# A change to a kernel

A Trainium2 kernel in raw Bass. Each change is traced through the code before it is run; then its result is given, and at the end why.

## The inputs

From the reference program:

~~~python
D_MODEL = 1024
BATCH = 1
SEQ = 256
DEPTH = 2
D_MIX = D_MODEL
GROUP_W = D_MIX // 4
HEAD_DIM = 64
GLA_HEADS = GROUP_W // HEAD_DIM
GLA_GATE_RANK = 16
GLA_GATE_NORMALIZER = 16.0
GLA_CHUNK = 64
FOX_HEADS = GROUP_W // HEAD_DIM
FOX_BLOCK = 128
SSM_HEADS = GROUP_W // HEAD_DIM
SSM_HEAD_DIM = HEAD_DIM
SSM_GROUPS = 2
SSM_STATE = 128
SSM_CONV = 4
SSM_CHUNK = 128
SSM_XBC = GROUP_W + 2 * SSM_GROUPS * SSM_STATE
SC_GROUPS = 4
SC_CONV = 3
D_FF = 2816
EPS = 1e-6
GLA_COLS = 4 * GROUP_W + GLA_GATE_RANK
FOX_COLS = 3 * GROUP_W + FOX_HEADS
SSM_COLS = GROUP_W + SSM_XBC + SSM_HEADS
SC_COLS = 3 * GROUP_W
IN_COLS = GLA_COLS + FOX_COLS + SSM_COLS + SC_COLS
NSA_HEADS = 8
NSA_KV_HEADS = 2
NSA_GROUP = NSA_HEADS // NSA_KV_HEADS
MOBA_HEADS = 8
MIX_WIDTH = (NSA_HEADS + MOBA_HEADS) * HEAD_DIM
ROT_DIM = HEAD_DIM // 4
ROPE_THETA = 500000.0
CMP_LEN = 32
CMP_STRIDE = 16
CMP_HIDDEN = 256
SLC_BLOCK = 64
SLC_TOPN = 16
WINDOW = 512
MOBA_BLOCK = 256
MOBA_TOPK = 3
def setup_inputs(seed=0):
    out = dict(first_inputs(seed))
    for name, value in second_inputs(seed + 1).items():
        if name != "x":
            out[name + "_2"] = value
    return out
def setup_inputs(seed=0):
    import zlib
    import numpy as np
    out = dict(_drawn_inputs(seed))
    spreads = {}
    factors = {'ffn1_norm': 3.231,
     'gla_b_gate': 3.86,
     'gla_norm': 8.0,
     'fox_b_forget': 2.673,
     'fox_q_norm': 6.02,
     'fox_k_norm': 7.46,
     'fox_out_norm': 4.628,
     'ssm_conv_b': 3.214,
     'ssm_norm': 4.972,
     'sc_out_norm': 5.037,
     'ffn2_norm': 5.89,
     'norm_ffn1_2': 8.0,
     'norm_mix_2': 8.0,
     'pos_ck_2': 8.0,
     'pos_cv_2': 18.985,
     'norm_ffn2_2': 8.0,
     'norm_final_2': 7.847}
    for name, (base, spread) in spreads.items():
        noise = np.random.default_rng([zlib.crc32(name.encode()), seed]).standard_normal(out[name].shape)
        drawn = base * np.exp(spread * noise) if base else spread * noise
        out[name] = jnp.asarray(drawn.astype(out[name].dtype))
    for name, factor in factors.items():
        out[name] = (out[name] * factor).astype(out[name].dtype)
    return out
~~~

## The kernel

This version passes the check below. Parts that the changes do not touch are left out, as marked.

~~~python
from contextlib import ExitStack
import numpy as np
import concourse.bass as bass
from concourse import mybir
F32 = mybir.dt.float32
F32R = mybir.dt.float32r
I32 = mybir.dt.int32
ALU = mybir.AluOpType
ACT = mybir.ActivationFunctionType
AX = mybir.AxisListType.X
P = 128
SEQ, D, FF, DEPTH = 256, 1024, 2816, 2
NT = SEQ // P
KD = D // P
# ... lines 15 to 18 left out
SLOT = 1024
RING = 6
AHEAD = 4
STEPS = FF // P
FFN_SLOTS = 3 * STEPS
CHUNKS1 = 30
WO_SLOTS = KD
# ... lines 26 to 30 left out
MIX2 = CHUNKS + WO_SLOTS
LAYER1 = 2 * FFN_SLOTS + MIX1
LAYER2 = 2 * FFN_SLOTS + MIX2
N_SLOTS = DEPTH * (LAYER1 + LAYER2)
NCMP = 15
# ... lines 36 to 41 stand in the diff
    assert c != NO_SLOT
    return c - (c > NO_SLOT)
IP_BANK1 = [6, 5, 4, 7] + [6 - m % 2 for m in range(4, CHUNKS1 // 2)]
SCORED1, TURNED1 = {21: 0, 22: 1}, {22: 0, 23: 1}
# ... lines 46 to 51 left out
GAIN_AT = {"gla": 0, "fox": 2, "ssd": 4, "sc": 6}
# ... lines 53 to 83 left out
    at, out = 0, {}
# ... lines 85 to 88 left out
CON, CON_W = columns([("ident", P), ("negq", P), ("negT", P), ("glam", P), ("greset", 2 * SEQ),
# ... lines 90 to 96 left out
    def add(self, name, bank, by_slot=None, times=1):
# ... lines 98 to 108 left out
    for T in range(NT):
        for half in range(2):
# ... lines 111 to 113 left out
    for T in range(NT):
        for half in range(2):
# ... lines 116 to 133 left out
        for name, bank in AFTER1.get(c, ()):
# ... lines 135 to 159 left out
        for at, name, bank in ((HID0_TURNED, ("hidT", 0), 7), (KC_DONE, "kc", 7), (CMP_SCORED, "cmp_st", 7), (CMP_BACK, "cmp_s", 2),
                               (CMP_TURNED, "cmp_pt", 2), (HID1_TURNED, ("hidT", 1), 1), (VC_DONE, "vc", 0),
                               (CMP_WEIGHED, ("cmp_o", 0), 2), (CMP_WEIGHED, ("cmp_o", 1), 3)):
# ... lines 163 to 171 left out
class Layer:
# ... lines 173 to 178 left out
        self.deep = l + blk * DEPTH
# ... lines 180 to 184 left out
    def bank(self, name):
        b, k, _, _ = self.turns.of[name]
        return b, self.l * self.turns.count[b] + (self.blk * DEPTH * TURNS1.count[b] + k)
    def fulls(self, name):
        b, _, k, _ = self.turns.of[name]
# ... lines 190 to 194 left out
    def splits(self, n):
        return self.split0 + n - sum(whole <= n for whole in self.whole) + 1 + RING
    def before(self, n):
        p = self.pos[n] - RING
# ... lines 199 to 205 stand in the diff
        def sem(name):
            return ctx.enter_context(nc.semaphore(name))
        raw = sb("raw", [P, RING, SLOT])
        whi = sb("whi", [P, RING, SLOT], F32R)
        wlo = sb("wlo", [P, RING, SLOT], F32R)
        x = sb("x", [P, NT, D])
        xs = sb("xs", [P, NT, D])
        turned = sb("turned", [P, KD, 2, SEQ], F32R)
        thi, tlo = turned[:, :, 0, :], turned[:, :, 1, :]
        gain = sb("gain", [P, 3 * KD])
        ones = sb("ones", [P, P])
# ... lines 217 to 220 left out
        con = sb("con", [P, CON_W])
# ... lines 222 to 226 left out
        stat = sb("stat", [P, 256])
        mix = sb("mix", [P, MIX_W])
        kept = mix[:, 0:4 * SEQ].rearrange("p (s c n) -> p s c n", s=2, c=2)
        twin = [ctx.enter_context(nc.psum_tensor(f"twin{b}", [P, 1024], F32)) for b in range(4)]
        tiles = [twin[s][:].rearrange("p (c n) -> p c n", c=2) for s in range(2)]
        bank = [twin[b // 2][:, (b % 2) * 512:(b % 2 + 1) * 512] for b in range(8)]
# ... lines 233 to 241 left out
        def carve(fields):
            part, at = {}, 0
# ... lines 244 to 250 left out
            return part
# ... lines 252 to 260 left out
            ("vsw", 512), ("mv", 1024), ("gate", 64), ("hidT", 512), ("hid", 128),
            ("hu", 128), ("hk", 64), ("hv", 128), ("hvr", 256), ("kc", 32), ("vcd", 512), ("cs", 256), ("cpT", 256),
            ("P", 2304), ("pt", 1536), ("nm", 8), ("rowsum", 8), ("fac", 8),
            ("cmx", 16), ("cfac", 16)])
        def m1(name, width):
# ... lines 266 to 272 stand in the diff
        hi_done = sem("hi_done")
        split_done = sem("split_done")
        slot_used = sem("slot_used")
        bank_full = [sem(f"bank_full{b}") for b in range(8)]
        bank_read = [sem(f"bank_read{b}") for b in range(8)]
        sq_done = sem("sq_done")
        ones_set = sem("ones_set")
        thi_done = sem("thi_done")
        lower_done, summed, rooted_done = sem("lower_done"), sem("summed"), sem("rooted_done")
        sg_done = sem("sg_done")
        hf_done = sem("hf_done")
        hhi_done = sem("hhi_done")
        act_own, dve_own = sem("act_own"), sem("dve_own")
        sm_max = sem("sm_max")
        events = {}
        def ev(name):
            if name not in events:
                events[name] = sem(name)
            return events[name]
        def wait_full(eng, L, name):
            b, _, _, by_slot = L.turns.of[name]
            if by_slot is None:
                eng.wait_ge(bank_full[b], L.fulls(name) + 1)
            else:
                eng.wait_ge(slot_used, L.slot0 + (by_slot + 1 + RING))
        def wait_drained(eng, L, name):
            b, k = L.bank(name)
            eng.wait_ge(bank_read[b], k + 2)
        def claim(pe, L, name):
            b, k = L.bank(name)
            pe.wait_ge(bank_read[b], k + 1)
            return bank[b]
        def updated(eng, L, w, T, half):
            if w == 0:
                b, k = L.bank(("R", 0) if (T, half) == (NT - 1, 1) else ("acc", 0, T, half))
                eng.wait_ge(bank_read[b], k + 1)
# ... lines 309 to 314 left out
        def early_ready(eng, L, w, j):
            if w == 1:
                eng.wait_ge(ev("early_lower"), 4 * L.deep + j + 1)
            else:
                wait_drained(eng, L, ("norm", w, j))
        def gain_of(L, w, k):
            return gain[:, w * KD + k:w * KD + k + 1]
# ... lines 322 to 326 left out
        def full(L, name, ins):
            ins.then_inc(bank_full[L.bank(name)[0]], 1)
        def drained(L, name, ins):
            ins.then_inc(bank_read[L.bank(name)[0]], 1)
# ... lines 331 to 358 left out
        layers = [Layer(l, blk) for blk in range(2) for l in range(DEPTH)]
# ... lines 360 to 362 left out
        def _(sp):
            def snap(value):
                return value if isinstance(value, int) else sp.snap(value)
            def load(L, n, i=0):
# ... lines 367 to 369 left out
                if last in L.whole:
                    free = snap(L.slot0 + (last + 1 + RING))
                    sp.wait_ge(slot_used, free)
                else:
                    free = snap(L.splits(last) + RING * i)
                    sp.wait_ge(split_done, free)
                sp.dma_start(raw[:, place, :], w_d[bass.ds(slot, 1)].rearrange("a p n -> (a p) n")).then_inc(s_raw[place], 16)
            def layer(l, blk):
                L = Layer(l, blk)
                mixer = MIX2 if blk else MIX1
                begun = L.deep == 0
# ... lines 381 to 392 stand in the diff
                row = snap(l + 0)
                done = snap(L.slot0 + RING)
                sp.wait_ge(slot_used, done)
                src, width = (par2_d, PAR2_W) if blk else (par1_d, PAR1_W)
                sp.dma_start(par[:, 0:width], src[bass.ds(row, 1)].rearrange("a p n -> (a p) n")).then_inc(s_par, 16)
                for n in range(FFN_SLOTS, FFN_SLOTS + mixer):
                    load(L, n)
                with sp.Fori(0, FFN_SLOTS // RING) as i:
                    for n in range(RING):
                        load(L, FFN_SLOTS + mixer + n, i)
                if L.deep == 2 * DEPTH - 1:
                    mixed = snap(L.slot0 + FFN_SLOTS + mixer + RING)
                    sp.wait_ge(slot_used, mixed)
                    sp.dma_start(last_gain, last_gain_d).then_inc(s_par, 16)
                row = snap(L.deep + 1)
                b, k = L.bank(("norm", 2, KD // 2 - 1))
                used = snap(k + 2)
                sp.wait_ge(bank_read[b], used)
                sp.dma_start(gain[:], gain_d[bass.ds(row, 1)].rearrange("a p n -> (a p) n")).then_inc(s_gain, 16)
# ... lines 412 to 416 left out
            sp.wait_ge(ev("first_ready"), 2)
            sp.dma_start(out_d[:, 0, :], xs[:, 0, :]).then_inc(s_out, 16)
            sp.wait_ge(ev("left_ready"), 1)
            sp.dma_start(out_d[:, NT - 1, 0:LEFT], xs[:, NT - 1, 0:LEFT]).then_inc(s_out, 16)
            sp.wait_ge(s_out, 3 * 16)
            sp.wait_ge(s_gain, 16 * (2 * DEPTH + 1))
            for place in range(RING):
                sp.wait_ge(s_raw[place], 16 * last_uses(place))
        @block.gpsimd
        def _(pool):
            def split_lo(L, n, i=0):
                place, _ = L.raw_use(n)
# ... lines 429 to 440 stand in the diff
                        split_lo(L, n, i + begun)
                for n in range(FFN_SLOTS, FFN_SLOTS + mixer):
                    if n not in L.whole:
                        split_lo(L, n)
# ... lines 445 to 447 left out
            power, v = stat[:, 16:17], stat[:, 24:24 + NT]
            pool.wait_ge(sq_done, 2 * DEPTH * 6 * NT)
            nc.gpsimd.memset(power, -0.5).then_inc(ev("power_set"), 1)
            pool.wait_ge(ev("power_set"), 1)
            for T in range(NT):
                pool.wait_ge(sq_done, 2 * DEPTH * 6 * NT + 2 * T + 2)
                nc.gpsimd.tensor_scalar(v[:, T:T + 1], stat[:, P + T:P + T + 1], stat[:, P + NT + T:P + NT + T + 1], EPS, ALU.add, ALU.add).then_inc(ev("last_mean"), 1)
                pool.wait_ge(ev("last_mean"), T + 1)
                nc.gpsimd.tensor_tensor(stat[:, T:T + 1], v[:, T:T + 1], power, ALU.pow).then_inc(ev("last_root"), 1)
        @block.tensor
        def _(pe):
            def wait_slot(L, n, i=0):
                pe.wait_ge(split_done, L.splits(n) + RING * i)
# ... lines 461 to 475 left out
            def fm_tile(L, n, out, i=0, w=0, ready=None, midway=None, wide=False):
# ... lines 477 to 480 left out
                fm_part(L, n, out, range(KD // 2, KD), w, False, True, ready, wide).then_inc(slot_used, 1)
            def head(L, w, n, first, second, wide=False):
                ready = lambda j: early_ready(pe, L, w, j)
                low, high = range(KD // 2), range(KD // 2, KD)
                wait_slot(L, n)
                fm_part(L, n, first, low, w, True, False, ready, wide)
                x_turned(L, w, 1)
                wait_slot(L, n + 1)
                fm_part(L, n + 1, second, low, w, wide, False, None, wide)
                fm_part(L, n, first, high, w, False, True, ready, wide).then_inc(slot_used, 1)
                fm_part(L, n + 1, second, high, w, False, True, None, wide).then_inc(slot_used, 1)
            def root_spread(L, w, name):
                out = claim(pe, L, name)
                pe.wait_ge(ev("root_ready"), 3 * L.deep + w + 1)
                for T in range(NT):
                    mm = pe.transpose(out[:, T * P:(T + 1) * P], stat[:, T:T + 1].to_broadcast([P, P]), ident)
                full(L, name, mm)
            def tm_half(L, n, out, T):
# ... lines 499 to 501 left out
                for k in range(KD):
# ... lines 503 to 509 left out
                    if T == NT - 1 and k % 4 == 3:
                        mm.then_inc(slot_used, 1)
# ... lines 512 to 533 left out
            def acc_slot(L, n, ahi, alo, acc, first=False, i=0, midway=None):
# ... lines 535 to 540 left out
                mm.then_inc(slot_used, 1)
            def tail(L, slots, acc, next_norm):
                last = slots[-1][0]
                for half in range(2):
                    for n, ahi, alo, inputs_ready in slots:
# ... lines 546 to 550 left out
                        if half == 1:
                            mm.then_inc(slot_used, 1)
                            if n == slots[0][0]:
                                x_turned(*next_norm, 0)
            def last_tail(L, slots, acc):
# ... lines 556 to 560 left out
                        acc_part(L, n, ahi, alo, acc, half, 0, False, n == last)
                for half in range(2):
                    for n, ahi, alo, _ in slots:
                        mm = acc_part(L, n, ahi, alo, acc, half, NT - 1, False, n == last)
# ... lines 565 to 583 stand in the diff
                accs = lambda T, half: ("acc", f, T, half)
                def gate_up(n, s, turn, i=0, midway=None, wide=True):
                    b, k = L.bank(("up", f, s))
                    pe.wait_ge(bank_read[b], k + turn + 1)
                    fm_tile(L, base + n, bank[2 * s], i, 2 * f, midway=midway, wide=wide)
                    fm_tile(L, base + n + 1, bank[2 * s + 1], i, 2 * f, wide=wide)
                def h_ready(step, i=0):
                    b, k = L.bank(("up", f, step % 2))
                    pe.wait_ge(bank_read[b], k + step // 2 + 2 + i)
                def down(n, step, i=0, first=False):
# ... lines 594 to 601 stand in the diff
                    down(7, 1, i)
                    gate_up(8, 1, i + 1, i)
                    down(10, 2, i)
                gate_up(FFN_SLOTS - 7, 0, STEPS // 2 - 1)
                gate_up(FFN_SLOTS - 5, 1, STEPS // 2 - 1, wide=False)
                slots = []
                for n, step, c in ((FFN_SLOTS - 3, STEPS - 3, SEQ), (FFN_SLOTS - 2, STEPS - 2, 0), (FFN_SLOTS - 1, STEPS - 1, 2 * SEQ)):
                    made = lambda step=step: h_ready(step)
                    slots.append((base + n, hhi[:, c:c + SEQ], hlo[:, c:c + SEQ], made))
# ... lines 611 to 614 left out
            def mask_scores(out, mask):
                ends = bass.AP(out.tensor, out.offset, [out.ap[0], (2 * P, 2), (1, P)])
                pe.matmul(ends, identR[:], mask.unsqueeze(1).to_broadcast([P, 2, P]), start=True, stop=False, skip_group_check=True)
            half_rows = lambda h: slice(HD * h, HD * h + HD)
# ... lines 619 to 637 left out
            def early_tile(L, c, n, out):
                if c in (2, 3):
                    fm_tile(L, n, out, w=1, midway=(lambda: root_spread(L, 1, ("R", "mix"))) if c == 2 else None)
                else:
                    fm_tile(L, n, out, ready=(lambda j: wait_drained(pe, L, ("norm", 1, j))) if c == 4 else None)
            def first_mixer(L):
# ... lines 644 to 653 left out
                def gate_logits():
                    out = claim(pe, L, "gla_z")
                    pe.wait_ge(s_par, 16 * L.deep + 16)
# ... lines 657 to 699 left out
                def state_outputs():
# ... lines 701 to 707 left out
                    for t in range(2):
                        c = t * SEQ
                        for e in range(2):
                            h = 2 * t + e
                            pe.matmul(out[half_rows(e), c:c + SEQ], xd[:, h * HD:(h + 1) * HD], Mt[:, h * 384:h * 384 + SEQ], start=(t == 0), stop=False,
                                      skip_group_check=True)
# ... lines 714 to 870 left out
            def second_mixer(L):
# ... lines 872 to 894 left out
                def compress(c, s, n, out):
# ... lines 896 to 899 left out
                    for k in range(4):
                        step = 4 * s + k
                        at, wide = (c * NCT + step) * 2 * NCMP, 32 if step < NCT - 1 else 2 * NCMP
# ... lines 903 to 930 left out
                def weighted(p):
# ... lines 932 to 936 left out
                    turned = lambda h: m2("pt", 1536)[:, (p % 2 * 2 + h) * 384:(p % 2 * 2 + h + 1) * 384]
# ... lines 938 to 954 left out
                def compressed_scores():
# ... lines 956 to 959 left out
                    for r in range(4):
                        mm = pe.matmul(out[32 * r:32 * r + 32, 0:SEQ], m2("kc", 32), qraw[:, r * SEQ:(r + 1) * SEQ], start=True, stop=True,
                                       skip_group_check=True)
# ... lines 963 to 995 left out
                for c in range(2, MIX2):
# ... lines 997 to 1006 left out
                    else:
                        n = c - CHUNKS
                        k = (n + 4) % KD
                        if n < 4:
                            wait_drained(pe, L, sums_of(8 + n))
                            acc_slot(L, FFN_SLOTS + c, early[1][:, n, 0, :], early[1][:, n, 1, :], wo, n == 0,
                                     midway=(lambda: hidden_turned(1)) if c == HID1_TURNED else None)
                        elif n < KD - 2:
                            if n == 4:
                                wait_drained(pe, L, ("cmp_o", 0))
                            acc_slot(L, FFN_SLOTS + c, thi[:, k, :], tlo[:, k, :], wo)
                        elif n == KD - 2:
                            made = lambda: wait_drained(pe, L, ("cmp_o", 1))
                            tail(L, [(FFN_SLOTS + c + t, thi[:, k + t, :], tlo[:, k + t, :], made) for t in range(2)], wo, (L, 2))
                    if c == HID0_TURNED:
                        hidden_turned(0)
                    if c == KC_DONE:
                        pe.wait_ge(s_par, 16 * L.deep + 16)
# ... lines 1025 to 1028 left out
                        scores_back()
                    if c == CMP_TURNED:
                        compressed_turned()
                    if c == VC_DONE:
                        compressed_values()
# ... lines 1034 to 1042 stand in the diff
                ffn(L, 1, (behind[at], 0) if at in behind else None)
        @block.scalar
        def _(act):
            def split_hi(L, n, i=0):
                place, uses = L.raw_use(n)
                act.wait_ge(s_raw[place], 16 * uses + 16 * i + 16)
                act.wait_ge(slot_used, L.slot0 + (L.before(n) + 1 + RING) + RING * i)
                cols = split_columns(L, n)
                nc.scalar.copy(whi[:, place, cols], raw[:, place, cols]).then_inc(hi_done, 1)
            def squares(L, w, half):
                for T in range(NT):
                    updated(act, L, w, T, half)
                    h = slice(half * 512, half * 512 + 512)
                    c = P + NT * half + T
                    nc.scalar.activation(xs[:, T, h], x[:, T, h], ACT.Square, scale=D ** -0.5,
                                     accum_out=stat[:, c:c + 1]).then_inc(sq_done, 1)
            def upper_x(L, w, half):
                for j in (2 * half, 2 * half + 1):
                    wait_full(act, L, ("norm", w, j))
                    for c in range(2):
                        k = 2 * j + c
                        nc.scalar.activation(turned_x(w, k)[:, 0, :], psum(L, ("norm", w, j))[:, c * SEQ:(c + 1) * SEQ], ACT.Copy,
                                             scale=gain_of(L, w, k)).then_inc(thi_done, 1)
# ... lines 1066 to 1068 left out
            def norm(L, w, soon):
                if w == 0:
                    act.wait_ge(s_gain, 16 * L.deep + 16)
                upper_x(L, w, 0)
                for n in soon[0:1]:
                    split_hi(L, n)
                squares(L, w, 0)
                for n in soon[1:2]:
                    split_hi(L, n)
                upper_x(L, w, 1)
                squares(L, w, 1)
# ... lines 1080 to 1087 stand in the diff
                    act.wait_ge(ev("rescaled"), 4 * L.deep + j + 1)
                    nc.scalar.copy(thi[:, 2 * j:2 * j + 2, :], psum(L, ("norm", 1, j))[:].rearrange("p (k n) -> p k n", k=2)).then_inc(ev("upper_again"), 1)
                    if j != 2:
                        split_hi(L, FFN_SLOTS + AHEAD + 1 + min(j, 2))
            def ffn(L, f, last=False):
                base = f * (FFN_SLOTS + (MIX2 if L.blk else MIX1))
                steps0 = (2 * L.deep + f) * STEPS
                def lower_kept(s, j, up, i=0):
                    act.wait_ge(slot_used, L.slot0 + (base + up + 1 + RING) + RING * i)
                    nc.scalar.copy(kept[:, s], tiles[s][:, :, SEQ:2 * SEQ]).then_inc(lower_done, 1)
                def step(s, j, between, behind, i=0, at=None):
# ... lines 1099 to 1101 left out
                    for n in between:
                        split_hi(L, base + n, i)
# ... lines 1104 to 1121 left out
            def first_mixer(L, own):
# ... lines 1123 to 1131 left out
                def with_squares(name, copy, square, done, source, scale=1.0):
                    wait_full(act, L, name)
                    nc.scalar.activation(square, source, ACT.Square).then_inc(done, 1)
                    drained(L, name, nc.scalar.activation(copy, source, ACT.Copy, scale=scale))
# ... lines 1136 to 1146 left out
                def upper(b, i, dst):
                    act.wait_ge(ev(f"{b}_scaled"), L.one)
                    nc.scalar.copy(dst, psum(L, f"{b}_r")[:].rearrange("p (t n) -> p t n", t=2)).then_inc(thi_done, 1)
                act.wait_ge(s_par, 16 * L.deep + 16)
                normalised(L)
                for c in range(STAGES1):
# ... lines 1153 to 1210 left out
                    if c == 30:
                        wait_drained(act, L, ("ip", DB))
                        nc.scalar.activation(m1("sq", 1024)[:, 512:1024], m1("dy", 512), ACT.Square).then_inc(ev("sc_squares"), 1)
# ... lines 1214 to 1217 left out
            def second_mixer(L, own):
# ... lines 1219 to 1222 left out
                def taken(m):
# ... lines 1224 to 1235 left out
                    elif m in (GATES, VSW):
                        T = int(m == VSW)
                        nc.scalar.activation(m2("gate", 64)[:, T * 32:T * 32 + 24], out[:, GW:GATED], ACT.Exp, scale=-1.0).then_inc(ev("gates_exp"), 1)
# ... lines 1239 to 1241 left out
                def pair_exps(p):
                    act.wait_ge(sm_max, DEPTH * 2 + L.l * PAIRS + (p + 1))
                    for h in range(2):
                        S = psum(L, ("s", p, h))
                        pr = probs_of(p, h)
                        for T, cols in ((0, slice(0, P)), (1, slice(P, 3 * P))):
                            f = p % 2 * 4 + T * 2 + h
                            ins = nc.scalar.activation(pr[:, cols], S[:, cols], ACT.Exp, bias=m2("nm", 8)[:, f:f + 1],
                                                       accum_out=m2("rowsum", 8)[:, f:f + 1])
# ... lines 1251 to 1259 left out
                def sums_kept(p):
# ... lines 1261 to 1264 left out
                    else:
                        nc.scalar.copy(early[1][:, p - 8, 0, :], source).then_inc(thi_done, 1)
                def upper(at, source):
                    nc.scalar.copy(thi[:, at:at + 2, :], source.rearrange("p (k n) -> p k n", k=2)).then_inc(ev("y_upper"), 1)
                def hidden_exp(c):
                    act.wait_ge(ev(f"gelu_in{c}"), L.one)
                    part = lambda ap: ap.rearrange("p (t n) -> p t n", n=32)[:, :, 0:2 * NCMP]
                    nc.scalar.activation(part(psum(L, ("hidT", c))[:, 128:192]), part(m2("hu", 128)[:, c * 64:c * 64 + 64]), ACT.Exp,
                                         scale=-2.0 * 0.044715 * (2.0 / np.pi) ** 0.5).then_inc(ev(f"gelu_e{c}"), 1)
                for c in range(MIX2):
# ... lines 1275 to 1288 left out
                    if c - 1 == CMP_BACK:
                        act.wait_ge(ev("cmp_max"), L.one)
                        scores = psum(L, "cmp_s")[:, 0:256]
                        nc.scalar.activation(scores, scores, ACT.Exp, scale=SCALE).then_inc(ev("cmp_exp"), 1)
                    if c - 1 == HID1_TURNED:
                        hidden_exp(1)
                    ahead = AHEAD + (LAST[M3] <= c <= CMP_SCORED)
                    if c >= AHEAD and c != CMP_SCORED and c + ahead < MIX2 + AHEAD and FFN_SLOTS + c + ahead not in L.whole:
                        split_hi(L, FFN_SLOTS + c + ahead)
# ... lines 1298 to 1304 left out
                        wait_full(act, L, "cmp_pt")
                        drained(L, "cmp_pt", nc.scalar.copy(m2("cpT", 256), psum(L, "cmp_pt")[:, 0:256]))
                    if c - 1 == CMP_WEIGHED:
                        for j in range(2):
                            act.wait_ge(ev("y_summed"), L.l * 2 + (j + 1))
# ... lines 1310 to 1323 stand in the diff
                nc.scalar.preload_act_table_set("silu_and_others")
                norm(L, 2, ())
                ffn(L, 1, at not in behind)
            end = layers[-1]
            for T in range(NT):
                for half in range(2):
                    wait_drained(act, end, ("acc", 1, T, half))
                    h, c = slice(half * 512, half * 512 + 512), P + NT * half + T
                    nc.scalar.activation(mix[:, 4096 + 512 * (2 * T + half):4608 + 512 * (2 * T + half)], x[:, T, h], ACT.Square, scale=D ** -0.5, accum_out=stat[:, c:c + 1]).then_inc(sq_done, 1)
                    if (T, half) == (NT - 1, 0):
                        act.wait_ge(ev("last_root"), 1)
                        act.wait_ge(ev("gained"), 2)
                        nc.scalar.activation(xs[:, 0, 512:D], xs[:, 0, 512:D], ACT.Copy, scale=stat[:, 0:1]).then_inc(ev("first_ready"), 1)
            act.wait_ge(ev("last_root"), NT)
            act.wait_ge(ev("gained"), 2 * NT)
            nc.scalar.activation(xs[:, NT - 1, LEFT:D], xs[:, NT - 1, LEFT:D], ACT.Copy, scale=stat[:, NT - 1:NT]).then_inc(ev("right_ready"), 1)
            act.wait_ge(ev("right_ready"), 1)
            nc.scalar.dma_start(out_d[:, NT - 1, LEFT:D], xs[:, NT - 1, LEFT:D]).then_inc(s_out, 16)
        @block.vector
        def _(dve):
# ... lines 1344 to 1362 left out
            def roots(own, squares_done, ready):
                dve.wait_ge(sq_done, squares_done)
                zero, v, t, vh = (bank[7][:, 2 * i:2 * i + NT] for i in range(4))
                y = stat[:, 0:NT]
                own.link(dve.memset(zero, 0.0))
                for T in range(NT):
                    own.step(dve.scalar_tensor_tensor(v[:, T:T + 1], zero[:, 0:1], stat[:, P + T:P + T + 1], stat[:, P + NT + T:P + NT + T + 1],
                                                      ALU.add, ALU.add))
                own.wait()
                own.link(dve.tensor_scalar(v, v, EPS, None, ALU.add))
                own.step(dve.tensor_scalar(vh, v, -0.5, None, ALU.mult))
                own.link(dve.tensor_scalar(t.bitcast(I32), v.bitcast(I32), 1, None, ALU.logical_shift_right))
                own.link(dve.tensor_scalar(y.bitcast(I32), t.bitcast(I32), -1.0, float(0x5f3759df), ALU.mult, ALU.add))
                for step in range(3):
                    own.link(dve.tensor_tensor(t, vh, y, ALU.mult))
                    own.link(dve.tensor_tensor(t, t, y, ALU.mult))
                    if step < 2:
                        own.link(dve.scalar_tensor_tensor(y, t, 1.5, y, ALU.add, ALU.mult))
                dve.scalar_tensor_tensor(y, t, 1.5, y, ALU.add, ALU.mult).then_inc(ready, 1)
            def lower_x(L, w, half):
                for j in (2 * half, 2 * half + 1):
                    dve.wait_ge(thi_done, 28 * L.deep + ((0, 8, 20)[w] + 2 * j + 2))
                    for c in range(2):
                        k = 2 * j + c
                        xhi, xlo = (turned_x(w, k)[:, i, :] for i in range(2))
                        ins = dve.scalar_tensor_tensor(xlo, psum(L, ("norm", w, j))[:, c * SEQ:(c + 1) * SEQ], gain_of(L, w, k),
                                                       xhi.bitcast(F32), ALU.mult, ALU.subtract)
                    if w == 1:
                        ins.then_inc(ev("early_lower"), 1)
                    else:
                        drained(L, ("norm", w, j), ins)
            def add_to_x(L, name, factor, half, tiles=range(NT)):
                for T in tiles:
                    wait_full(dve, L, name(T, half))
                    part = x[:, T, half * 512:(half + 1) * 512]
                    drained(L, name(T, half), dve.scalar_tensor_tensor(part, psum(L, name(T, half))[:], factor, part, ALU.mult, ALU.add))
            def norm(L, own, w, added=None):
                for half in range(2):
                    if added is not None:
# ... lines 1402 to 1407 stand in the diff
                    out = psum(L, ("norm", 1, j))
                    for c in range(2):
                        part = out[:, c * SEQ:(c + 1) * SEQ]
                        ins = dve.scalar_tensor_tensor(part, part, gain_of(L, 1, 2 * j + c), root[:], ALU.mult, ALU.mult)
                    ins.then_inc(ev("rescaled"), 1)
                def lower(j):
                    dve.wait_ge(ev("upper_again"), 4 * L.deep + j + 1)
                    drained(L, ("norm", 1, j), dve.tensor_tensor(tlo[:, 2 * j:2 * j + 2, :], psum(L, ("norm", 1, j))[:].rearrange("p (k n) -> p k n", k=2),
                                                                 thi[:, 2 * j:2 * j + 2, :].bitcast(F32), ALU.subtract))
                scaled(0)
                for j in range(1, KD // 2):
                    scaled(j)
                    lower(j - 1)
                lower(KD // 2 - 1)
# ... lines 1422 to 1424 left out
            def ffn(L, f):
                base = f * (FFN_SLOTS + (MIX2 if L.blk else MIX1))
                steps0 = (2 * L.deep + f) * STEPS
                def step(s, j, up, i=0, at=None, wide=True):
                    c = s * SEQ if at is None else at
                    both, gate, h = tiles[s][:, :, 0:SEQ], kept[:, s, 0, :], tiles[s][:, 1, 0:SEQ]
                    if wide:
                        dve.wait_ge(lower_done, (2 * L.deep + f) * (STEPS - 1) + (j + 1) + 2 * i)
                        dve.tensor_tensor(both, both, kept[:, s], ALU.add).then_inc(summed, 1)
                        dve.wait_ge(summed, (2 * L.deep + f) * (STEPS - 1) + (j + 1) + 2 * i)
                    else:
                        dve.wait_ge(slot_used, L.slot0 + (base + up + 1 + RING) + RING * i)
                    if j == 0:
                        wait_drained(dve, L, ("R", f))
# ... lines 1439 to 1442 left out
                    dve.tensor_tensor(hlo[:, c:c + SEQ], h, hhi[:, c:c + SEQ].bitcast(F32), ALU.subtract).then_inc(bank_read[2 * s + 1], 1)
# ... lines 1444 to 1452 left out
            def set_masks():
                dve.wait_ge(s_rest, 16)
# ... lines 1455 to 1473 left out
            def first_mixer(L, own):
# ... lines 1475 to 1478 left out
                dve.wait_ge(s_par, 16 * L.deep + 16)
# ... lines 1480 to 1548 left out
                def decayed(h):
                    g, part = h // 2, slice(h * 384, (h + 1) * 384)
# ... lines 1551 to 1556 left out
                def normal(name, i):
                    wait_full(dve, L, name)
                    gain_of_head = p1(("fqg", "fkg")[i])
                    part = slice(i * 512, (i + 1) * 512)
# ... lines 1561 to 1590 left out
                def scaled(b):
                    wait_full(dve, L, f"{b}_r")
                    out = psum(L, f"{b}_r")
                    for t in range(2):
                        part, g = slice(t * SEQ, (t + 1) * SEQ), GAIN_AT[b] + t
# ... lines 1596 to 1714 left out
            def second_mixer(L, own):
# ... lines 1716 to 1790 left out
                part = lambda ap: ap.rearrange("p (t n) -> p t n", n=32)[:, :, 0:2 * NCMP]
                mine = lambda name, c: part(m2(name, 128)[:, c * 64:(c + 1) * 64])
                def gelu(c):
                    wait_full(dve, L, ("hidT", c))
                    out = psum(L, ("hidT", c))
                    turned, t1, t2 = (part(out[:, i * 64:(i + 1) * 64]) for i in range(3))
# ... lines 1797 to 1804 left out
                    if c == 0:
                        drained(L, ("hidT", 0), dve.tensor_tensor(part(m2("hk", 64)), turned, hv, ALU.mult))
# ... lines 1807 to 1813 left out
                def moba_remainders(p):
                    dve.wait_ge(thi_done, 28 * L.deep + (16 + p - 7))
                    hi, lo = (early[1][:, p - 8, i, :] for i in range(2))
                    drained(L, sums_of(p), dve.tensor_tensor(lo, psum(L, sums_of(p))[:, 0:SEQ], hi.bitcast(F32), ALU.subtract))
# ... lines 1818 to 1821 left out
                for c in range(MIX2):
# ... lines 1823 to 1836 left out
                    if c - 1 == CMP_BACK:
# ... lines 1838 to 1840 left out
                        dve.tensor_tensor(s3, s3, bc(cmx.unsqueeze(2), [P, 16, 16]), ALU.subtract).then_inc(ev("cmp_max"), 1)
# ... lines 1842 to 1882 left out
                        for j in range(2):
                            out = psum(L, ("cmp_o", j))
                            drained(L, ("cmp_o", j), remainders_of_y(j, 2 * j, out[:]))
            dve.memset(ones[:], 1.0).then_inc(ones_set, 1)
# ... lines 1887 to 1897 stand in the diff
                (first_mixer, second_mixer)[L.blk](L, own)
                norm(L, own, 2, (L, lambda T, half: ("wo", T, half), 1.0))
                ffn(L, 1)
                if at in behind:
                    norm(behind[at], own, 0, (L, lambda T, half: ("acc", 1, T, half), 0.5))
            end = layers[-1]
            dve.wait_ge(s_par, 16 * 2 * DEPTH + 16)
            acc = lambda T, half: ("acc", 1, T, half)
            for T in range(NT):
                for half in range(2):
                    add_to_x(end, acc, 0.5, half, (T,))
                    cols = slice(half * 512, half * 512 + 512)
                    wait_drained(dve, end, acc(T, half))
                    dve.tensor_tensor(xs[:, T, cols], x[:, T, cols], last_gain[:, cols], ALU.mult).then_inc(ev("gained"), 1)
                    if (T, half) == (NT - 1, 0):
                        dve.wait_ge(ev("gained"), 1)
                        dve.wait_ge(ev("last_root"), 1)
                        dve.tensor_scalar(xs[:, 0, 0:512], xs[:, 0, 0:512], stat[:, 0:1], None, ALU.mult).then_inc(ev("first_ready"), 1)
            dve.wait_ge(ev("gained"), 2 * NT)
            dve.wait_ge(ev("last_root"), NT)
            dve.tensor_scalar(xs[:, NT - 1, 0:LEFT], xs[:, NT - 1, 0:LEFT], stat[:, NT - 1:NT], None, ALU.mult).then_inc(ev("left_ready"), 1)
def constants():
    con = np.zeros((P, CON_W), np.float32)
# ... lines 1921 to 1931 left out
    for at, picks in ((1, ((0, 0, 1), (1, -1, 0))), (3, ((2, 0, 1), (3, -1, 0))), (5, ((2, 1, 0), (3, 0, 1))), (7, ((0, 1, 0), (1, 0, 1)))):
# ... lines 1933 to 1937 left out
    n, T = np.arange(16)[None, None, None, :], np.arange(NT)[None, :, None, None]
# ... lines 1939 to 1967 left out
    for at, col in columns:
        out[:, at:at + col.shape[1]] = col
    return out
def first_mixer_slots(w_in, w_out):
    names = ["a_q", "a_k", "a_v", "a_g", "a_lr", "b_q", "b_k", "b_v", "b_f", "c_z", "c_xbc", "c_dt", "d_b", "d_c", "d_v"]
    widths = [GW] * 4 + [16] + [GW] * 3 + [H] + [GW, 3 * GW, H] + [GW] * 3
    part = dict(zip(names, np.split(w_in, np.cumsum(widths)[:-1], axis=1)))
# ... lines 1975 to 1986 left out
def second_mixer_slots(w_in, w_ck1, w_cv1, w_out):
# ... lines 1988 to 1993 left out
    turned = [[fm(moba[:, c + t * P:c + (t + 1) * P]) for c in (0, 512)] for t in range(4)]
# ... lines 1995 to 2019 left out
def first_parameters(a, l):
# ... lines 2021 to 2038 left out
    put("ygain", np.concatenate([a[n][l] for n in ("gla_norm", "fox_out_norm", "ssm_norm", "sc_out_norm")]).reshape(KD, P).T)
    return par
def second_parameters(a, l):
    par = np.zeros((P, PAR2_W), np.float32)
    for name, source in (("posk", "pos_ck_2"), ("posv", "pos_cv_2")):
        par[:, PAR2[name][0]:PAR2[name][1]] = a[source][l].reshape(NCT, 2, HD).transpose(1, 2, 0).reshape(P, NCT)
    ck2, cv2 = rows_tiles(a["w_ck2_2"][l]), rows_tiles(a["w_cv2_2"][l])
    par[:, PAR2["ck2"][0]:PAR2["ck2"][1]] = np.concatenate([ck2, ck2], axis=2).reshape(P, 4 * HD)
    par[:, PAR2["cv2"][0]:PAR2["cv2"][1]] = cv2.reshape(P, 2 * HD)
    return par
def kernel(**inputs):
    import concourse.bacc as bacc
    from concourse.bass_utils import run_bass_kernel_spmd
    a = {name: np.asarray(value) for name, value in inputs.items()}
    gains = [a[n][l] for l in range(DEPTH) for n in ("ffn1_norm", "mix_norm", "ffn2_norm")]
# ... lines 2054 to 2059 stand in the diff
        "last_gain": np.ascontiguousarray(replicated(a["norm_final_2"])),
        "par1": np.stack([first_parameters(a, l) for l in range(DEPTH)]),
        "par2": np.stack([second_parameters(a, l) for l in range(DEPTH)]),
        "con": constants(),
# ... lines 2064 to 2066 left out
    out_d = nc.dram_tensor("out_0_dram", (P, NT, D), F32, kind="ExternalOutput").ap()
    build(nc, *args, out_d)
    result = run_bass_kernel_spmd(nc, [{f"in_{n}_dram": v for n, v in arrays.items()}], core_ids=[0])
    return np.asarray(result.results[0]["out_0_dram"]).transpose(1, 0, 2).reshape(1, SEQ, D)
~~~

## The check

Each version is built for the chip and then run in the instruction-level simulator with its race detector on. The run must end, and the outputs must be finite and agree with the reference within bounds. A version can fail by a data race, a semaphore race, a deadlock, NaN or inf, wrong values, a read of memory that it has not written, or a refusal by the build. The simulator fills memory that was never written with NaN and refuses most reads of bytes that still belong to an earlier tile.

## Change 1, to the kernel above

~~~diff
--- before.py
+++ after.py
@@ -36,6 +36,7 @@
 NCT = 16
 MIX_W = 16600
 SPARE = 8192
+WARM = 10
 LEFT = 640
 XBC1, XBC2, XBC0, ROWS, ZG, GG, FQ, FK, GQ, GK, FV, GV, DC, DV, DB = range(CHUNKS1 // 2)
 def slot1(c):
@@ -199,7 +200,7 @@
         while p >= 0 and p not in self.pos:
             p -= RING
         return self.pos.index(p) if p >= 0 else p
-def build(nc, x_d, w_d, gain_d, last_gain_d, par1_d, par2_d, con_d, out_d):
+def build(nc, x_d, xt_d, w_d, gain_d, last_gain_d, par1_d, par2_d, con_d, out_d):
     with ExitStack() as ctx:
         def sb(name, shape, dt=F32):
             return ctx.enter_context(nc.sbuf_tensor(name, shape, dt))
@@ -266,7 +267,9 @@
             return mix[:, M1_[name]:M1_[name] + width]
         def m2(name, width):
             return mix[:, M2_[name]:M2_[name] + width]
-        s_x = [sem(f"x_loaded{part}") for part in range(3)]
+        xt = mix[:, SPARE:SPARE + KD * SEQ].rearrange("p (k n) -> p k n", k=KD)
+        s_x = [sem(f"x_loaded{T}") for T in range(NT)]
+        s_xt = [sem(f"xt_loaded{part}") for part in range(3)]
         s_rest = sem("rest_of_con_loaded")
         s_con, s_par, s_gain, s_out = sem("con_loaded"), sem("par_loaded"), sem("gain_loaded"), sem("out_stored")
         s_raw = [sem(f"raw_loaded{i}") for i in range(RING)]
@@ -381,12 +384,11 @@
                 if begun:
                     for n in range(RING):
                         load(L, n)
-                        if n < 2:
-                            for j in range(2 - n):
-                                cols = slice(n * 512 + j * 256, 512 + n * 512 if n else 256 + j * 256)
-                                sp.dma_start(x[:, :, cols], x_d[:, :, cols]).then_inc(s_x[n + 2 * j], 16)
-                        if n == 0:
-                            sp.wait_ge(s_raw[0], 16)
+                        if n == 1:
+                            sp.dma_start(xt[:, 4:8], xt_d[:, 4:8]).then_inc(s_xt[2], 16)
+                        if n == 2:
+                            for T in range(NT):
+                                sp.dma_start(x[:, T, :], x_d[:, T, :]).then_inc(s_x[T], 16)
                 with sp.Fori(0, FFN_SLOTS // RING - begun) as i:
                     for n in range(RING):
                         load(L, n, i + begun)
@@ -429,12 +431,24 @@
                 pool.wait_ge(hi_done, L.splits(n) - RING + RING * i)
                 cols = split_columns(L, n)
                 nc.gpsimd.tensor_tensor(wlo[:, place, cols], raw[:, place, cols], whi[:, place, cols].bitcast(F32), ALU.subtract).then_inc(split_done, 1)
-            pool.wait_ge(split_done, 1 + RING)
+            def lower_half(n, half):
+                cols = slice(half * 512, half * 512 + 512)
+                return nc.gpsimd.tensor_tensor(wlo[:, n, cols], raw[:, n, cols], whi[:, n, cols].bitcast(F32), ALU.subtract)
+            pool.wait_ge(split_done, RING)
+            pool.wait_ge(s_raw[0], 16)
+            nc.gpsimd.tensor_copy(whi[:, 0, 512:SLOT], raw[:, 0, 512:SLOT]).then_inc(hi_done, 1)
+            for n in range(3):
+                pool.wait_ge(hi_done, n + 1)
+                pool.wait_ge(ev("early_rest"), n + 1)
+                lower_half(n, 1).then_inc(split_done, 1)
+            pool.wait_ge(hi_done, 4)
+            lower_half(3, 0).then_inc(ev("fourth_rest"), 1)
+            lower_half(3, 1).then_inc(split_done, 1)
             for L in layers:
                 mixer = MIX2 if L.blk else MIX1
                 begun = L.deep == 0
                 if begun:
-                    for n in range(1, RING):
+                    for n in range(4, RING):
                         split_lo(L, n)
                 with pool.Fori(0, FFN_SLOTS // RING - begun) as i:
                     for n in range(RING):
@@ -565,19 +579,47 @@
                         if half == 1:
                             mm.then_inc(slot_used, 1)
             def x_turned(L, w, half):
-                if L.deep + w == 0:
-                    pe.wait_ge(s_x[half], 16)
                 for T in range(NT):
                     updated(pe, L, w, T, half)
                 outs = [claim(pe, L, ("norm", w, j)) for j in (2 * half, 2 * half + 1)]
                 for j, out in zip((2 * half, 2 * half + 1), outs):
-                    if L.deep + w == 0 and j == 1:
-                        pe.wait_ge(s_x[2], 16)
                     for c in range(2):
                         for T in range(NT):
                             k = 2 * j + c
                             mm = pe.transpose(out[:, c * SEQ + T * P:c * SEQ + (T + 1) * P], x[:, T, k * P:(k + 1) * P], ident)
                     full(L, ("norm", w, j), mm)
+            def first_half_tile(L, n, half):
+                out, first = bank[n], half * (KD // 2)
+                if (n, half) == (0, 0):
+                    pe.wait_ge(ev("early_hi"), 1)
+                else:
+                    pe.wait_ge(hi_done, n + 1)
+                for k in range(first, first + KD // 2):
+                    if n == 0:
+                        pe.wait_ge(ev("first_lower"), k + 1)
+                    pe.matmul(out, whi[:, n, k * P:(k + 1) * P], turned[:, k].rearrange("p c n -> p (c n)"), start=k == 0, stop=False, skip_group_check=True)
+                if half:
+                    pe.wait_ge(split_done, n + 1 + RING)
+                elif n < 3:
+                    pe.wait_ge(ev("early_rest"), n + 1)
+                else:
+                    pe.wait_ge(ev("fourth_rest"), 1)
+                for k in range(first, first + KD // 2):
+                    mm = pe.matmul(out[:, 0:SEQ], wlo[:, n, k * P:(k + 1) * P], thi[:, k, :], start=False, stop=k == KD - 1, skip_group_check=True)
+                if half:
+                    mm.then_inc(slot_used, 1)
+            def first_steps(L):
+                for j in range(KD // 2):
+                    pe.sem_inc(bank_full[j], 1)
+                for half in range(2):
+                    for n in range(2):
+                        first_half_tile(L, n, half)
+                for half in range(2):
+                    first_half_tile(L, 2, half)
+                pe.wait_ge(s_con, 16)
+                root_spread(L, 0, ("R", 0))
+                for half in range(2):
+                    first_half_tile(L, 3, half)
             def ffn(L, f, next_norm):
                 base = f * (FFN_SLOTS + (MIX2 if L.blk else MIX1))
                 steps0 = (2 * L.deep + f) * STEPS
@@ -594,8 +636,11 @@
                     h_ready(step, i)
                     c = (step % 2) * SEQ
                     acc_slot(L, base + n, hhi[:, c:c + SEQ], hlo[:, c:c + SEQ], accs, first, i)
-                head(L, 2 * f, base, bank[0], bank[1], wide=True)
-                gate_up(2, 1, 0, midway=lambda: root_spread(L, 2 * f, ("R", f)))
+                if L.deep + f == 0:
+                    first_steps(L)
+                else:
+                    head(L, 2 * f, base, bank[0], bank[1], wide=True)
+                    gate_up(2, 1, 0, midway=lambda: root_spread(L, 2 * f, ("R", f)))
                 down(4, 0, first=True)
                 with pe.Fori(0, STEPS // 2 - 2) as i:
                     gate_up(5, 0, i + 1, i)
@@ -1034,9 +1079,9 @@
                     if c == CMP_WEIGHED:
                         compressed_weighted()
             pe.sem_inc(slot_used, RING)
-            pe.wait_ge(s_con, 16)
             pe.wait_ge(ones_set, 1)
-            x_turned(layers[0], 0, 0)
+            for _ in range(WARM):
+                pe.matmul(bank[6][:, 0:P], ones[:], ones[:], start=True, stop=True)
             for at, L in enumerate(layers):
                 ffn(L, 0, (L, 1))
                 (first_mixer, second_mixer)[L.blk](L)
@@ -1080,8 +1125,21 @@
                 for n in soon[2:]:
                     split_hi(L, n)
                 split_hi(L, ffn_slot(L, w))
-                if L.deep + w == 0:
-                    nc.scalar.dma_start(con[:, P:CON_W], con_d[:, P:CON_W]).then_inc(s_rest, 16)
+            def first_norm(L):
+                act.wait_ge(s_gain, 16)
+                for half in range(2):
+                    for k in range(4 * half, 4 * half + 4):
+                        if k % 2 == 0:
+                            act.wait_ge(s_xt[min(k // 2, 2)], 16)
+                        nc.scalar.activation(thi[:, k, :], xt[:, k, :], ACT.Copy, scale=gain_of(L, 0, k)).then_inc(thi_done, 1)
+                    split_hi(L, 1 + half)
+                act.wait_ge(s_x[0], 16)
+                for half in range(2):
+                    h, c = slice(half * 512, half * 512 + 512), P + NT * half
+                    nc.scalar.activation(xs[:, 0, h], x[:, 0, h], ACT.Square, scale=D ** -0.5, accum_out=stat[:, c:c + 1]).then_inc(sq_done, 1)
+                split_hi(L, 3)
+                split_hi(L, AHEAD)
+                nc.scalar.dma_start(con[:, P:CON_W], con_d[:, P:CON_W]).then_inc(s_rest, 16)
             def normalised(L):
                 root_kept(L, ("R", "mix"))
                 for j in range(KD // 2):
@@ -1310,14 +1368,18 @@
                             if j == 0:
                                 act.wait_ge(slot_used, L.slot0 + (FFN_SLOTS + LAST[MV1] + 1 + RING))
                             upper(2 * j, psum(L, ("cmp_o", j))[:])
+            nc.scalar.dma_start(gain[:], gain_d[0]).then_inc(s_gain, 16)
+            for part in range(2):
+                nc.scalar.dma_start(xt[:, 2 * part:2 * part + 2], xt_d[:, 2 * part:2 * part + 2]).then_inc(s_xt[part], 16)
+            nc.scalar.preload_act_table_set("silu_and_others")
             nc.scalar.dma_start(ident, con_d[:, 0:P]).then_inc(s_con, 16)
-            nc.scalar.dma_start(gain[:], gain_d[0]).then_inc(s_gain, 16)
-            nc.scalar.preload_act_table_set("silu_and_others")
-            split_hi(layers[0], 0)
             own = Own(act, act_own)
             for at, L in enumerate(layers):
                 mixer = MIX2 if L.blk else MIX1
-                norm(L, 0, (1, 2, 3) if at == 0 else (AHEAD - 1,))
+                if at == 0:
+                    first_norm(L)
+                else:
+                    norm(L, 0, (AHEAD - 1,))
                 ffn(L, 0)
                 norm(L, 1, (FFN_SLOTS + AHEAD - 1,))
                 (first_mixer, second_mixer)[L.blk](L, own)
@@ -1402,6 +1464,30 @@
                         add_to_x(*added, half)
                     lower_x(L, w, half)
                 roots(own, L.deep * (6 * NT) + (w + 1) * 2 * NT, ev("root_ready"))
+            def first_norm(L, own):
+                def lower_first(n):
+                    dve.tensor_tensor(wlo[:, n, 0:512], raw[:, n, 0:512], whi[:, n, 0:512].bitcast(F32), ALU.subtract).then_inc(ev("early_rest"), 1)
+                dve.wait_ge(s_raw[0], 16)
+                dve.tensor_copy(whi[:, 0, 0:512], raw[:, 0, 0:512]).then_inc(ev("early_hi"), 1)
+                for k in range(KD):
+                    dve.wait_ge(thi_done, k + 1)
+                    ins = dve.scalar_tensor_tensor(tlo[:, k, :], xt[:, k, :], gain_of(L, 0, k), thi[:, k, :].bitcast(F32), ALU.mult, ALU.subtract)
+                    ins.then_inc(ev("first_lower"), 1)
+                    if k % 2:
+                        dve.wait_ge(ev("first_lower"), k + 1)
+                        dve.sem_inc(bank_read[k // 2], 1)
+                    if k == 3:
+                        dve.wait_ge(ev("early_hi"), 1)
+                        lower_first(0)
+                        dve.wait_ge(hi_done, 2)
+                        lower_first(1)
+                dve.wait_ge(hi_done, 3)
+                lower_first(2)
+                dve.wait_ge(s_x[1], 16)
+                for half in range(2):
+                    h, c = slice(half * 512, half * 512 + 512), P + NT * half + 1
+                    dve.scalar_tensor_tensor(xs[:, 1, h], x[:, 1, h], 1.0 / D, x[:, 1, h], ALU.mult, ALU.mult, accum_out=stat[:, c:c + 1]).then_inc(sq_done, 1)
+                roots(own, 2 * NT, ev("root_ready"))
             def normalised(L):
                 wait_drained(dve, L, ("R", "mix"))
                 def scaled(j):
@@ -1887,11 +1973,8 @@
             for b in range(8):
                 dve.sem_inc(bank_read[b], 1)
             dve.sem_inc(split_done, RING)
-            dve.wait_ge(hi_done, 1)
-            dve.tensor_tensor(wlo[:, 0, :], raw[:, 0, :], whi[:, 0, :].bitcast(F32), ALU.subtract).then_inc(split_done, 1)
-            dve.wait_ge(s_con, 16)
             own = Own(dve, dve_own)
-            norm(layers[0], own, 0)
+            first_norm(layers[0], own)
             for at, L in enumerate(layers):
                 ffn(L, 0)
                 norm(L, own, 1, (L, lambda T, half: ("acc", 0, T, half), 0.5))
@@ -2054,6 +2137,7 @@
     gains += [a[n][l] for l in range(DEPTH) for n in ("norm_ffn1_2", "norm_mix_2", "norm_ffn2_2")]
     arrays = {
         "x": np.ascontiguousarray(a["x"][0].reshape(NT, P, D).transpose(1, 0, 2)),
+        "xt": np.ascontiguousarray(a["x"][0].T.reshape(KD, P, SEQ).transpose(1, 0, 2)),
         "w": stream(a),
         "gain": np.concatenate([np.stack(gains).reshape(2 * DEPTH, 3 * KD, P).transpose(0, 2, 1),
                                 np.zeros((1, P, 3 * KD), np.float32)]),
~~~

### Trace

1. Inventory, in diff order.
- `WARM = 10`; `build` gains `xt_d`; `xt` is `mix` columns 8192 to 10239; `s_x` has two semaphores, `s_xt` three.
- SP: loads `xt[:, 4:8]` after slot 1 and two `x` tiles after slot 2. The wait on `s_raw[0]` goes.
- Pool: copies the right half of `whi` slot 0 with a `hi_done` increment; makes right halves of `wlo` 0..2 and both halves of 3; `split_lo` starts at 4.
- PE: `x_turned` loses its `s_x` waits. `first_half_tile` and `first_steps` use banks 0..3, `bank_full[0..3]`, `early_hi`, `first_lower`, `early_rest`, `fourth_rest`. Warm matmuls write bank 6.
- ACT: `first_norm` writes `thi` from `xt`, splits 1, 2, 3, 4 and squares `x` tile 0. The old `split_hi(layers[0], 0)` goes.
- DVE: `first_norm` makes the left half of `whi` 0, all of `tlo`, left halves of `wlo` 0..2, squares of tile 1 and the roots. The full split of slot 0 goes.
- Host: array `xt` placed after `x`.

2. Does the host order match? The dictionary runs x, xt, w, gain and so on, as does the signature. `xt` is `x.T` of shape [1024,256], reshaped to [8,128,256] and transposed to [128,8,256]. Element [p,k,n] is x[n, 128k+p], which is what the transposes gave. The shapes agree.

3. Space: `xt` ends at 8192+2048 = 10240, below `MIX_W` 16600. `kept` takes 0..1023. No buffer grows. Later users of the spare range are partly in lines left out.

4. Is `xt` loaded before its reads? ACT waits at k=0 for `s_xt[0]` (k 0..1), at k=2 for `s_xt[1]` (k 2..3), at k=4 and 6 for `s_xt[2]` (k 4..7). DVE waits `thi_done >= k+1` before reading `xt[:, k]`, which carries ACT's waits, `s_gain` included. Closed.

5. Removed waits on `x`. DVE's later `add_to_x` reads tile 0, whose load only ACT awaits. `roots` waits `sq_done >= 2*NT` = 4. The four increments are two from ACT and two from DVE, so 4 needs all of them, and ACT's follow `s_x[0]`. Tile 1 has DVE's own wait. The mixed increments are harmless here, because only the full total is awaited.

6. Identity: PE waits `s_con` 16 before `root_spread(L, 0, ("R", 0))`. Later transposes follow it. The `ones` operand has `ones_set`.

7. Balancing counts. PE adds 1 to `bank_full[0..3]` in place of the four norm tiles. DVE adds 1 to `bank_read[0..3]` after k=1, 3, 5, 7, each after its own `first_lower` wait. Old norms gave one of each per bank, if norm j sits in bank j. First writes into banks 0..3 meet no earlier tenant. The increments of slots 0 and 1 make `slot_used` 8, the value that step 0 awaits (`up` 1: 1+1+6). Consistent.

8. `split_done`. DVE puts in 6 and Pool waits 6. Then Pool's right half 0 makes 7, and halves 1, 2, 3 make 8, 9, 10. Before each of the first three, `early_rest >= n+1` covers DVE's left half. For slot 3 the left half runs earlier on Pool, with no wait between it and the `split_done` increment. Its semaphore `fourth_rest` is awaited by PE before the left part. Its columns are disjoint from the right half. PE waits `n+1+6` for right halves. One engine increments past 6, so the counts are unambiguous.

9. `hi_done`. In the old code ACT alone made it, from slot 0 up. Now slot 0's right half comes from Pool:
`nc.gpsimd.tensor_copy(whi[:, 0, 512:SLOT], ...).then_inc(hi_done, 1)`
and slots 1, 2, 3, 4 come from ACT through `split_hi`. Are the two streams ordered? Pool's copy waits `split_done >= 6` and `s_raw[0]`. ACT's split of slot 1 follows `s_gain`, `s_xt[0..1]`, its four activations, `s_raw[1]`, and a `slot_used` threshold of -5+1+6 = 2, met by PE's starting 6. None of these depends on Pool's copy or on `hi_done`. They are therefore unordered.

10. Who waits for value 1? Pool itself, for n=0: `pool.wait_ge(hi_done, n + 1)` with 1. It is met by Pool's own copy or by ACT's slot 1. Pool's next instruction `lower_half(0, 1)` reads `whi[:, 0, 512:]`, just written by that copy. `early_rest >= 1` also precedes it: DVE makes that after k=3 and its own left copy, which says nothing of Pool's copy. If ACT's increment comes first, the wait does not stand for the copy's completion.

11. Value 2 on PE. In order, PE runs tile (0,0) with `early_hi`, then (1,0) with `hi_done >= 2`, then (0,1) with `hi_done >= 1`. The pairs that make 2 are Pool's copy plus ACT slot 1, or ACT slots 1 and 2. ACT's slot 2 follows `thi` 4..7, `s_xt[2]` and `s_raw[2]`, and again nothing from Pool. So (0,1) can read `whi[:, 0, 512:1024]` with Pool's copy not ordered before it. Does the earlier `first_lower` wait help? It is DVE's count from `thi_done`; DVE itself waits `s_raw[0]` but not Pool's copy. Nothing closes it. PE's `split_done` wait comes only after the `whi` matmuls of that half.

12. Do DVE's waits share the fault? `hi_done >= 2` before `lower_first(1)`: any two of the increments contain ACT's slot 1, as ACT goes in order. `hi_done >= 3` likewise contains slot 2. Data are covered there, though different increments may meet the value. Pool's 4 contains slot 3.

13. Could timing hide it? Pool's copy probably runs early, since it needs only the first weight load, and ACT needs gain, four `xt` pieces and slot 1. Values would then be right. A detector based on ordering rather than on the observed time still sees two engines raising one semaphore with no order between them, and a wait for 1 that either increment meets.

14. Other placements. DVE's copy of `whi[:, 0, 0:512]` is awaited through `early_hi` before `lower_first(0)`. SP reloads raw 0 on `split_done`, which follows both readers. Pool touches SBUF only. PE's matmul takes 512 moving columns into one 2 KiB bank, the limit the Trainium skill's PSUM page gives. `xs` tile 0 (ACT) and tile 1 (DVE) are disjoint, as are the `stat` columns 128, 130 and 129, 131.

15. Weighing. No certain wrong value, hang or illegal operand shows. The open fault is `hi_done` raised by Pool and ACT without order, met first at Pool's wait for 1, then at PE's waits for 2 and 1. The same fault could be reported as a data race on `whi` slot 0, but the ambiguous wait comes first. A semaphore race is the forecast.

Verdict before the run: it fails with a semaphore race (chance of passing: 14 in 100).

### Result

The version failed with a semaphore race.

~~~text
SemaphoreRace: Activation (I-8951) increments semaphore 116:hi_done from 1 to 2 and is not ordered after Pool (I-909)'s wait for it >= 1, which can be met by Pool (I-907) (incremented it to 1) and also by this update: on hardware the wait may pass after either.
~~~

## Trying a fix

Steps 9 and 10 found it: Pool's copy (I-907) and Activation's split (I-8951) both raise `hi_done`, so Pool's wait for 1 (I-909) is ambiguous. A separate event for the copy, forwarded by Activation before slot 1, leaves one ordered raiser and keeps every total.

~~~diff
--- before.py
+++ after.py
@@ -437,5 +437,5 @@
             pool.wait_ge(split_done, RING)
             pool.wait_ge(s_raw[0], 16)
-            nc.gpsimd.tensor_copy(whi[:, 0, 512:SLOT], raw[:, 0, 512:SLOT]).then_inc(hi_done, 1)
+            nc.gpsimd.tensor_copy(whi[:, 0, 512:SLOT], raw[:, 0, 512:SLOT]).then_inc(ev("right_hi"), 1)
             for n in range(3):
                 pool.wait_ge(hi_done, n + 1)
@@ -1133,4 +1133,7 @@
                             act.wait_ge(s_xt[min(k // 2, 2)], 16)
                         nc.scalar.activation(thi[:, k, :], xt[:, k, :], ACT.Copy, scale=gain_of(L, 0, k)).then_inc(thi_done, 1)
+                    if half == 0:
+                        act.wait_ge(ev("right_hi"), 1)
+                        act.sem_inc(hi_done, 1)
                     split_hi(L, 1 + half)
                 act.wait_ge(s_x[0], 16)
~~~

Activation alone now raises `hi_done`: 1 stands for Pool's copy, 2 for slot 1, and so on, which also closes the PE waits for 2 and 1. The new wait forms no cycle, since Pool's copy needs only the first six of `split_done` and `s_raw[0]`. `sq_done` keeps two raisers but only its total is awaited. The risks are one more semaphore and a hidden fault in the removed norm's bookkeeping or in left-out lines. Chance of passing: 80 in 100.

The patched version passed the check.

The run confirms that one ordered raiser of `hi_done` passes the check; the patched version was not run on a chip. The patch cures the fault. It gives up an overlap: ACT's split of slot 1, and all ACT work behind it, now waits for Pool's copy. Pool's copy raised `hi_done` to 1 and I-8951 raised it from 1 to 2, so I-8951 is ACT's first increment, which by the printed code is the split of slot 1.

## Why change 1 failed

An increment that a wait did not count, and that can also meet the wait in place of a counted one, is safe only when it is ordered after the wait or after the increments counted. Before the change ACT alone raised `hi_done`, slot 0 first.

A chip could be harmed (not run): if ACT finishes slots 1 and 2 first, PE passes its waits for 2 and 1 and can read `whi[:, 0, 512:1024]` before Pool has written it. That needs a late Pool copy.

The trace in hindsight. The forecast was right, with the true cause. Step 9 found the two unordered sources and step 10 the wait for 1; step 11 adds the reader on PE.

Step 13 says the copy "needs only the first weight load". It also stands behind `pool.wait_ge(split_done, RING)`, value 6, as step 9 had said. Step 14 says the reload of raw 0 "follows both readers". Four instructions read raw 0, two on DVE and two on Pool, and the wait after Pool's copy was the ambiguous one.

The patched version settles the doubts over `x` loads, bank counts and slot 3's left half for the simulator only. Steps 3 and 7 lean partly on left-out lines.

To carry over. When a second engine comes to raise a counting semaphore, check for every wait on it that each increment the wait does not count, and that can also meet the wait in place of a counted one, is ordered after the wait or after the increments that it counts.
